# A change to a kernel

A Trainium2 kernel in Tile. Each change is traced through the code before it is run; then its result is given, and at the end why.

## The inputs

From the reference program:

~~~python
D_MODEL = 1024
BATCH = 1
SEQ = 1024
DEPTH = 2
CTX_LEN = 256
GRID_W = 64
D_MIX = D_MODEL
W_BR = D_MIX // 4
EPS = 1e-6
RW_HEAD = 64
RW_HEADS = W_BR // RW_HEAD
RW_DECAY_RANK = 64
RW_A_RANK = 64
RW_SHIFT = 3 * W_BR + 2 * RW_DECAY_RANK + 2 * RW_A_RANK
RW_COLS = RW_SHIFT + W_BR
RW_GN_EPS = 64e-5
S5_CH = 16
S5_GROUPS = W_BR // S5_CH
S5_P = 64
S5_COLS = 2 * W_BR
SSD_HEADDIM = 64
SSD_HEADS = W_BR // SSD_HEADDIM
SSD_NGROUPS = 2
SSD_N = 64
SSD_CONV = 5
SSD_CHUNK = 128
SSD_XBC = W_BR + 2 * SSD_NGROUPS * SSD_N
SSD_COLS = SSD_XBC + 2 * SSD_HEADS + W_BR
GLA_HEADS = 4
GLA_DK = (W_BR // 2) // GLA_HEADS
GLA_DV = W_BR // GLA_HEADS
GLA_RANK = 16
GLA_TAU = 16.0
GLA_CHUNK = 64
GLA_COLS = 2 * GLA_HEADS * GLA_DK + W_BR + 2 * GLA_RANK + W_BR
N_IN = RW_COLS + S5_COLS + SSD_COLS + GLA_COLS
kernel_name = 'hybrid_parallel_heads_rwkv7_s5_ssd_gla_dit'
_first_inputs = setup_inputs
_narrow_inputs = setup_inputs
~~~

The reference program's inputs, by name, type and shape:

~~~text
x: float32 [1, 1024, 1024]
c: float32 [1, 1024]
ctx: float32 [1, 256, 1024]
c_ctx: float32 [1024]
ada_w: float32 [2, 1024, 3072]
ada_b: float32 [2, 3072]
norm_pre: float32 [2, 1024]
norm_post: float32 [2, 1024]
w_in: float32 [2, 1024, 3368]
w_out: float32 [2, 1024, 1024]
rw_mu: float32 [2, 1024]
rw_w0: float32 [2, 2, 256]
rw_w2: float32 [2, 2, 64, 256]
rw_a0: float32 [2, 2, 256]
rw_a2: float32 [2, 2, 64, 256]
rw_kk: float32 [2, 256]
rw_ka: float32 [2, 256]
rw_rk: float32 [2, 4, 64]
rw_ln_w: float32 [2, 256]
rw_ln_b: float32 [2, 256]
s5_a_re: float32 [2, 2, 16, 64]
s5_a_im: float32 [2, 2, 16, 64]
s5_log_dt: float32 [2, 2, 16]
s5_b_re: float32 [2, 2, 16, 64, 16]
s5_b_im: float32 [2, 2, 16, 64, 16]
s5_c_re: float32 [2, 2, 16, 16, 64]
s5_c_im: float32 [2, 2, 16, 16, 64]
s5_d: float32 [2, 256]
s5_glu_w: float32 [2, 256, 256]
s5_glu_b: float32 [2, 256]
ssd_conv_w: float32 [2, 5, 512]
ssd_conv_b: float32 [2, 512]
ssd_dt_bias: float32 [2, 2, 4]
ssd_a_log: float32 [2, 2, 4]
ssd_d: float32 [2, 4]
ssd_norm: float32 [2, 256]
gla_g2: float32 [2, 2, 16, 128]
gla_gb: float32 [2, 2, 128]
gla_norm: float32 [2, 256]
~~~

## The kernel

This version passes the check below. Parts that the changes do not touch are left out, as marked.

~~~python
import functools
import itertools
import math
from contextlib import ExitStack
import numpy as np
import concourse.bass as bass
import concourse.tile as tile
from concourse import mybir
F32 = mybir.dt.float32
F32R = mybir.dt.float32r
I32 = mybir.dt.int32
AF = mybir.ActivationFunctionType
OP = mybir.AluOpType
PSUM = bass.MemoryType.PSUM
DRAM = bass.MemoryType.DRAM
L = 2
TX = 1024
TC = 256
NT = TX + TC
D = 1024
KD = D // 128
TS = NT + 8
EPS = 1e-6
GN_EPS = 64e-5
RWC = math.exp(-0.5)
XBLK = [(256, 512), (768, 512), (0, 256)]
BLK = [(0, 256), (256, 512), (768, 512)]
RW0, S50, SD0, GL0 = 0, 1280, 1792, 2568
def _r(a, n):
    return list(range(a, a + n))
CH_TILES = {
# ... lines 32 to 42 left out
TOK_TILES = {
    "gv": _r(GL0 + 256, 256), "gg": _r(GL0 + 544, 256), "sz": _r(SD0 + 520, 256),
}
W_SLOTS = []
# ... lines 47 to 51 left out
W_IDX = {s: i for i, s in enumerate(W_SLOTS)}
PAR = {}
# ... lines 54 to 59 left out
NPAR = _o
MAT = {}
# ... lines 62 to 65 left out
NMAT = _o
# ... lines 67 to 72 left out
CON, ACON, RCON = {}, {}, {}
# ... lines 74 to 80 left out
def width(d):
    return sum(w for _, w in d.values())
def constants():
    cs = [np.zeros((128, width(d)), np.float32) for d in (CON, ACON, RCON)]
    def put(n, a):
        for c, d in zip(cs, (CON, ACON, RCON)):
            if n in d:
                o, w = d[n]
                c[:, o:o + w] = np.asarray(a, np.float32).reshape(128, w)
# ... lines 90 to 118 left out
def _cols(v):
    return np.ascontiguousarray(np.asarray(v).reshape(-1, 128).T)
# ... lines 121 to 142 left out
        def put(n, v):
            o, c = PAR[n]
            par[l][:, o:o + c] = np.asarray(v).reshape(128, c)
# ... lines 146 to 165 left out
        def putm(n, v):
            o, c = MAT[n]
            mat[l][:, o:o + c] = v.reshape(128, c)
# ... lines 169 to 178 left out
        def puts(n, v):
            o, c = S5P[n]
            s5p[l][:v.shape[0], o:o + c] = v.reshape(v.shape[0], c)
# ... lines 182 to 191 left out
PA = dict(pc=2, ps=3, pz=1, pj=2)
PS = dict(px=2, pu=1, p5=1, pi=1, pb=2, ps=1)
PC = dict(pn=2, pj=5)
NT_, NQ_, NH_ = (8,11,6)
ORDER = (3, 2, 4, 1, 0)
SJ = (3,5,6,7,9,10,11)
MO = 'pgsr'
RL = ('sm rp rl hp tp qp|re rx', 're hp tp qp rx|rp sm rl')
CL = ('oy oo ob|oa', 'oa oy oo|ob')
RA = "pvpv"
AA = "ppvv"
EG = dict(bk="aa", ad="pppp", dg="aaaa", bb="pp", b0="p", b1="v", tk="pp", am="p", ar="vp", sp="p", bt="aa")
RN = (3, 2, 10)
NF = 2
WB = (4, 4)
G1 = ("misc gk", "misc gk")
LE = "vvvv"
AL = "hp sm rp tp qp"
class K:
    def __init__(self, nc, tc, A, es):
        self.nc, self.tc, self.A = nc, tc, A
        self.cp = es.enter_context(tc.tile_pool(name="cp", bufs=1))
        self.con = self.cp.tile([128, width(CON)], F32, name="con")
        nc.sync.dma_start(out=self.con, in_=A["con"])
        self.dr = es.enter_context(tc.tile_pool(name="dr", bufs=1, space=DRAM))
        self.yd = [self.dr.tile([D, NT], F32, name=f"yd{l}") for l in range(L)]
        self.hd = self.dr.tile([D, NT], F32, name="hd")
        self.s5t, self.md, self.pars = {}, {}, {}
    def c(self, n):
        if n in CON:
            o, w = CON[n]
            return self.con[:, o:o + w]
        o, w = (RCON if self.rwkv else ACON)[n]
        return self.pcon[:, o:o + w]
    def load_con(self, rwkv):
        self.rwkv = rwkv
        d, n = (RCON, "rcon") if rwkv else (ACON, "acon")
        self.pcon = self.S(n, [128, width(d)])
        self.nc.sync.dma_start(out=self.pcon, in_=self.A[n])
        a, b = (MAT["w2"][0], NMAT) if rwkv else (0, MAT["w2"][0])
        self.mat, self.mat0 = self.S(n + "m", [128, b - a]), a
        self.nc.sync.dma_start(out=self.mat, in_=self.A["mat"][self.l, :, a:b])
    def pools(self, es, nts=0, nq=0, nh=0, left=(), right=(), **psum):
        self.npsum, self.nt, self.nq, self.nh = psum, nts, nq, nh
        pool = lambda n, **kw: es.enter_context(self.tc.tile_pool(name=n, bufs=1, reuse_waits="tile", **kw))
        for side, names in (("left", left), ("right", right)):
            for n in names:
                setattr(self, n, pool(n, side=side))
        self.where = {}
        self.pp = {t: pool("p_" + t, space=PSUM) for t in psum}
    def T(self, name, shape=(128, NT), dt=F32):
        return self.tp.tile(list(shape), dt, name=name, tag="T", bufs=self.nt)
    def Q(self, name, shape=(128, 512), dt=F32):
        return self.qp.tile(list(shape), dt, name=name, tag="Q", bufs=self.nq)
    def H(self, name, shape=(128, 4, 160), dt=F32):
        return self.hp.tile(list(shape), dt, name=name, tag="H", bufs=self.nh)
    def S(self, name, shape, dt=F32, bufs=1):
        return self.sm.tile(list(shape), dt, name=name, tag=name, bufs=bufs)
    def P(self, tag="ps"):
        return self.pp[tag].tile([128, 512], F32, name=tag, tag=tag, bufs=self.npsum[tag])
    def ring(self, name, shape, n):
        ts = [self.Q(name, shape) for _ in range(n)]
        for t in ts:
            self.nc.gpsimd.memset(t, 0.0)
        return itertools.cycle(ts)
    def put(self, out, in_):
        self.nc.scalar.dma_start(out=out, in_=in_)
    def mm(self, out, lhsT, rhs, start=True, stop=True):
        self.nc.tensor.matmul(out, lhsT, rhs, start=start, stop=stop, skip_group_check=True)
    def act(self, out, in_, f, bias=None, scale=None):
        kw = {}
        if bias is not None:
            kw["bias"] = bias
        if scale is not None:
            kw["scale"] = scale
        self.nc.scalar.activation(out=out, in_=in_, func=f, **kw)
    def tt(self, out, a, b, op, e="v"):
        (self.nc.vector if e == "v" else self.nc.gpsimd).tensor_tensor(out, a, b, op)
    def ts(self, out, a, s1, s2, op0, op1, e="v"):
        (self.nc.vector if e == "v" else self.nc.gpsimd).tensor_scalar(out, a, s1, s2, op0, op1)
    def stt(self, out, a, s, b, op0, op1):
        self.nc.vector.scalar_tensor_tensor(out, a, s, b, op0, op1)
    def load_par(self, l):
        self.pars[l] = self.cp.tile([128, NPAR], F32, name="par", tag="par", bufs=2)
        self.nc.sync.dma_start(out=self.pars[l], in_=self.A["par"][l])
    def p(self, n, i=0, w=1, l=None):
        o, c = PAR[n]
        return self.pars[self.l if l is None else l][:, o + i:o + i + w]
    def m(self, n):
        o, c = MAT[n]
        return self.mat[:, o - self.mat0:o - self.mat0 + c]
    def rsqrt(self, tag, in_, scale, eps):
        n, w = in_.shape[1], dict(qn=2, qs=5, qg=20).get(tag, 8)
        x, y, t = [self.cp.tile([128, w], F32, name=tag + v, tag=tag + v, bufs=2)[:, :n] for v in "xyt"]
        self.ts(x, in_, scale, eps, OP.mult, OP.add)
        self.ts(y.bitcast(I32), x.bitcast(I32), -0.5, 1597463007.0, OP.mult, OP.add)
        for _ in range(3):
            self.tt(t, y, y, OP.mult)
            self.stt(t, t, -0.5, x, OP.mult, OP.mult)
            self.stt(y, t, 1.5, y, OP.add, OP.mult)
        return y
    def head_norm(self, tag, ps, sq, scale, eps):
        n = sq.shape[1] // 128
        for j in range(n):
            self.mm(ps[:, 2 * j:2 * j + 2], sq[:, j * 128:(j + 1) * 128], self.c("bones")[:, ::64])
        y = self.rsqrt(tag, ps[:, :2 * n], scale, eps)
        for j in range(n):
            for h in range(2):
                self.mm(ps[64 * h:64 * h + 64, j * 128:(j + 1) * 128], y[:, 2 * j + h:2 * j + h + 1].to_broadcast([128, 64]), self.c("ident"))
    def y_out(self, Y, jobs, row, scale):
        for i in range(2):
            for j0 in range(jobs[0], jobs[-1] + 1, 4):
                js = [j for j in jobs if j0 <= j < j0 + 4]
                ps = self.P()
                for j in js:
                    self.nc.tensor.transpose(ps[:, (j - j0) * 128:(j - j0 + 1) * 128],
                                             Y[j // 5][:, j % 5, i * 128:(i + 1) * 128], self.c("ident"))
                n = 128 * len(js)
                yt = self.Q("yt")
                self.act(yt[:, :n], ps[:, :n], AF.Copy, scale=scale[i])
                self.put(self.yd[self.l][row + i * 128:row + (i + 1) * 128, j0 * 128:j0 * 128 + n], in_=yt[:, :n])
    def gla(self, src, outs):
        nc, c = self.nc, self.c
        t0 = 0 if outs else TC
        misc = src["misc"]
        ngb = self.S("ngb", [128, 2])
        self.ts(ngb, self.p("ggb", 0, 2), -1.0, None, OP.mult, OP.bypass)
        ES = []
        for d in range(2):
            e, s = self.T("g_e"), self.T("g_s")
            for b0, n in BLK:
# ... lines 323 to 325 left out
                self.act(s[:, b0:b0 + n], ps[:, :n], AF.Relu, bias=ngb[:, d:d + 1], scale=-1.0)
            ES.append((e, s))
        for e, s in ES:
            self.act(e, e, AF.Exp, scale=-1.0)
        for e, s in ES:
            self.act(e, e, AF.Ln, bias=c("one"))
            self.tt(s, s, e, OP.add, "p")
        qe, ke = [], []
        gall, gs = self.S("gall", [128, 2, 20, 4]), self.S("g_gs", [128, 2, 20])
        k, q = src["gk"], src["gq"]
        for d in range(2):
# ... lines 337 to 343 left out
            mid, last = (32, 63) if d == 0 else (31, 0)
            cm = self.S("g_cm", [128, 20], bufs=2)
            em = self.S("g_em", [128, 20], bufs=2)
            nc.vector.tensor_copy(cm, c3[:, :, mid])
            self.act(em, cm, AF.Exp, scale=-1.0 / 16)
# ... lines 349 to 351 left out
            self.act(e2, cs, AF.Exp, scale=1.0 / 16)
            g = gs[:, d]
            l3 = e1.rearrange("p (a b) -> p a b", b=64)[:, :, last]
            if d == 0:
                self.tt(g[:, 0:19], l3[:, 0:19], em[:, 1:20], OP.mult)
                nc.vector.tensor_copy(g[:, 19:20], l3[:, 19:20])
            else:
                self.tt(g[:, 0:3], l3[:, 3:0:-1], em[:, 2::-1], OP.mult)
                self.tt(g[:, 3:4], l3[:, 0:1], em[:, 19:20], OP.mult)
                self.tt(g[:, 4:19], l3[:, 19:4:-1], em[:, 18:3:-1], OP.mult)
                nc.vector.tensor_copy(g[:, 19:20], l3[:, 4:5])
            self.tt(gall[:, d], g.unsqueeze(2).to_broadcast([128, 20, 4]),
                    c("bm4").unsqueeze(1).to_broadcast([128, 20, 4]), OP.mult)
            self.tt(e2, k, e2, OP.mult, "p")
            self.stt(e1[:, t0:], q[:, t0:], 32.0 ** -0.5, e1[:, t0:], OP.mult, OP.mult)
            qe.append(e1)
            ke.append(e2)
        V = src["gv"]
        kring = self.ring("g_kp", [128, 2, 2, 128], 2)
        pring = self.ring("g_pa", [128, 4, 128], 2)
        Y = [self.T("g_Y", [128, 5, 256]) for _ in range(2)]
        St = Sp = None
        for s in range(20):
            ch = [s, 3 - s if s < 4 else 23 - s]
            jb = [x // 2 for x in ch]
            if s % 2 == 0:
                kp = next(kring)
                ps = self.P()
                for d in range(2):
                    nc.tensor.transpose(ps[:, d * 128:(d + 1) * 128], ke[d][:, jb[d] * 128:(jb[d] + 1) * 128], c("ident"))
                p3 = ps[:, :256].rearrange("p (a b) -> p a b", a=2)
                nc.scalar.copy(kp[0:64, :, 0, :], p3[0:64])
                nc.vector.tensor_copy(kp[64:128, :, 1, :], p3[64:128])
                first = s == 0 if s < 4 else s < 12
                if first and (outs or s >= 4):
                    for j in (jb if jb[0] != jb[1] else jb[:1]):
                        self.gla_pair(j, qe, ke, next(pring), V, Y)
            if s > 0 and (outs or s >= 4):
                ps = self.P("pc")[:, :256]
                for d in range(2):
                    r = 64 * (ch[d] % 2)
                    self.mm(ps[r:r + 64], qe[d][:, ch[d] * 64:(ch[d] + 1) * 64], St[:, d, :])
                for d in range(2):
                    j, r = jb[d], 64 * (ch[d] % 2)
                    y = Y[j // 5][r:r + 64, j % 5, :]
                    self.tt(y, ps[r:r + 64], y, OP.add)
            if s == 19:
                break
            ps = self.P("pc")[:, :128]
            for d in range(2):
                j, r = jb[d], ch[d] % 2
                for h in range(4):
                    self.mm(ps[32 * h:32 * h + 32, d * 64:(d + 1) * 64], kp[:, d, r, 32 * h:32 * h + 32], V[j // 5][:, j % 5, h * 64:(h + 1) * 64])
            cur = ps.rearrange("p (d v) -> p d v", d=2)
            Sd = self.S("g_Sd", [128, 2, 64], bufs=2)
            if Sp is not None:
                self.tt(Sd, cur, Sp, OP.add)
                cur = Sd
            Sn = self.Q("g_S", [128, 2, 256])
            self.tt(Sn.rearrange("p d (h v) -> p d h v", h=4), cur.unsqueeze(2).to_broadcast([128, 2, 4, 64]),
                    gall[:, :, s, :].unsqueeze(3).to_broadcast([128, 2, 4, 64]), OP.mult)
            self.tt(Sd, cur, gs[:, :, s:s + 1].to_broadcast([128, 2, 64]), OP.mult)
            Sp = Sd
            St = Sn
        jobs = list(range(0 if outs else 2, 10))
        gg = src["gg"]
        for h in range(2):
            a = max(jobs[0] - h * 5, 0)
            n = 5 - a
            y4 = Y[h][:, a:, :].rearrange("p j (h v) -> p (j h) v", h=4)
            sq = self.T("g_sq", [128, 5, 256])
            s4 = sq[:, a:, :].rearrange("p j (h v) -> p (j h) v", h=4)
            self.tt(s4, y4, y4, OP.mult, "p")
            ss = self.S("g_ss", [128, 20], bufs=2)
            nc.vector.tensor_reduce(ss[:, :4 * n], s4, mybir.AxisListType.X, OP.add)
            rs = self.rsqrt("qg", ss[:, :4 * n], 1.0 / 64, EPS)
            self.tt(y4, y4, rs.unsqueeze(2).to_broadcast([128, 4 * n, 64]), OP.mult)
            self.tt(Y[h][:, a:, :], Y[h][:, a:, :], gg[h][:, a:, :], OP.mult, "p")
        self.y_out(Y, jobs, 768, [self.p("glan", i) for i in range(2)])
    def gla_pair(self, j, qe, ke, pa, V, Y):
        nc, c = self.nc, self.c
        pm = []
        halves = [slice(0, 64), slice(64, 128)]
        for d in range(2):
            qb = self.Q("g_qb", [128, 4, 128])
            self.tt(qb, qe[d][:, j * 128:(j + 1) * 128].unsqueeze(1).to_broadcast([128, 4, 128]),
                    c("bm4").unsqueeze(2).to_broadcast([128, 4, 128]), OP.mult, "p")
            ps = self.P()[:, :256]
            for h in halves:
                self.mm(ps[h], ke[d][:, j * 128 + h.start:j * 128 + h.stop], qb[:, :, h])
            z = self.Q("g_P", [128, 4, 64])
            nc.gpsimd.memset(z, 0.0)
            nc.vector.copy_predicated(z, c("gmF" if d == 0 else "gmB").bitcast(I32).unsqueeze(1).to_broadcast([128, 4, 64]),
                                      ps.rearrange("p (a b) -> p a b", b=64))
            pm.append(z)
        for h in halves:
            self.tt(pa[h, :, h], pm[0][h], pm[1][h], OP.add, "p")
        ps = self.P()
        for h in range(4):
            self.mm(ps[:, h * 64:(h + 1) * 64], pa[:, h, :], V[j // 5][:, j % 5, h * 64:(h + 1) * 64])
        nc.scalar.copy(Y[j // 5][:, j % 5, :], ps[:, :256])
    def ssd(self, src, outs):
        nc, c = self.nc, self.c
        jobs = list(range(0 if outs else 2, 10))
        sx = {}
        for i, nm in ((2, "sB"), (3, "sC"), (0, "sx0"), (1, "sx1")):
# ... lines 458 to 466 left out
        x0, x1, B, C = [sx[n] for n in ("sx0", "sx1", "sB", "sC")]
        st = self.Q("s_st")[:, :256]
        nc.sync.dma_start(out=st, in_=self.A["stri"])
        stri = self.S("stri", [128, 2, 128], F32R)
        nc.scalar.copy(stri.rearrange("p d s -> p (d s)"), st)
        ps = self.P()
        misc = src["misc"]
        for j in range(10):
            self.mm(ps[:, j * 8:(j + 1) * 8], misc[:, j * 128:(j + 1) * 128], c("ident")[:, 32:40])
        dt = self.S("s_dt", [128, 10, 8])
        la = self.S("s_la", [128, 10, 8])
        t = self.S("s_t", [128, 10, 8])
        p3 = ps[:, 0:80].rearrange("p (a b) -> p a b", b=8)
        self.tt(dt, p3, self.p("dtb", 0, 8).unsqueeze(1).to_broadcast([128, 10, 8]), OP.add)
        self.act(t, dt, AF.Abs)
        self.act(t, t, AF.Exp, scale=-1.0)
        self.act(t, t, AF.Ln, bias=c("one"))
        self.stt(dt, dt, 0.0, t, OP.max, OP.add)
        ea = self.S("s_ea", [128, 8])
        self.act(ea, self.p("alog", 0, 8), AF.Exp)
        self.stt(la, dt, -1.0, ea.unsqueeze(1).to_broadcast([128, 10, 8]), OP.mult, OP.mult)
        lah, lal = self.S("s_lah", [128, 10, 8], F32R), t
        nc.scalar.copy(lah, la)
        self.tt(lal, la, lah.bitcast(F32), OP.subtract)
        lap = (lah.bitcast(F32), lal)
        ps = self.P()
        pv = ps[:, 0:240].rearrange("p (k d a b) -> p k d a b", k=3, d=2, b=4)
        for d in range(2):
            for kk, m in enumerate((c("tri" + "FB"[d]), stri[:, d].bitcast(F32), c("ones"))):
                self.mm(pv[:, kk, d], m, la[:, :, d * 4:(d + 1) * 4])
        ex = self.S("s_ex", [128, 3, 2, 10, 4])
        self.act(ex.rearrange("p k d a b -> p (k d a b)"), ps[:, 0:240], AF.Exp)
        sw = self.S("s_sw", [128, 2, 10, 4])
        dt2 = dt.rearrange("p a (d b) -> p d a b", d=2)
        self.tt(sw, ex[:, 1], dt2, OP.mult)
        xt = [self.T("s_xt", [128, 5, 256]) for _ in range(2)]
        Bt = self.T("s_Bt", [128, 10, 128])
        for j in range(10):
            ps = self.P()
            for i, t in enumerate((x0, x1, B)):
                nc.tensor.transpose(ps[:, i * 128:(i + 1) * 128], t[:, j * 128:(j + 1) * 128], c("ident"))
            nc.scalar.copy(xt[j // 5][:, j % 5, :], ps[:, 0:256])
            nc.vector.tensor_copy(Bt[:, j, :], ps[:, 256:384])
        Y = [self.T("s_Y", [128, 5, 256]) for _ in range(2)]
        cring = self.ring("s_cp", [128, 2, 128], 2)
        sring = self.ring("s_S", [128, 2, 256], 2)
        dc = self.S("s_dc", [128, 2, 10, 2])
        for g in range(2):
            a, h = slice(64 * g, 64 * g + 64), slice(2 * g, 2 * g + 2)
            nc.scalar.copy(dc[a, 0], ex[a, 2, 0, :, h])
            nc.scalar.copy(dc[a, 1, 0:2], ex[a, 2, 1, 1::-1, h])
            nc.scalar.copy(dc[a, 1, 2:10], ex[a, 2, 1, 9:1:-1, h])
        St = Sp = None
        for s in range(10):
            tl = [s, 1 - s if s < 2 else 11 - s]
            if (s == 0 or 2 <= s < 6) and (outs or s >= 2):
                for j in tl:
                    self.ssd_pair(j, B, C, next(cring), xt, stri, lap, dt, Y)
            if s > 0 and (outs or s >= 2):
                ps = self.P("pc")
                for d in range(2):
                    self.mm(ps[:, d * 256:(d + 1) * 256], C[:, tl[d] * 128:(tl[d] + 1) * 128], St[:, d, :])
                yt = self.Q("s_yt", [128, 2, 256])
                for d in range(2):
                    j = tl[d]
                    y = Y[j // 5][:, j % 5]
                    self.tt(yt[:, d].rearrange("p (h v) -> p h v", h=4), ps[:, d * 256:(d + 1) * 256].rearrange("p (h v) -> p h v", h=4),
                            ex[:, 0, d, j].unsqueeze(2).to_broadcast([128, 4, 64]), OP.mult)
                    self.tt(y, y, yt[:, d], OP.add, "p")
            if s == 9:
                break
            ps = self.P("pc")
            xw = self.Q("s_xw", [128, 2, 4, 64])
            for d in range(2):
                j = tl[d]
                self.tt(xw[:, d], xt[j // 5][:, j % 5, :].rearrange("p (h v) -> p h v", h=4),
                        sw[:, d, j, :].unsqueeze(2).to_broadcast([128, 4, 64]), OP.mult, "p")
                for g in range(2):
                    self.mm(ps[64 * g:64 * g + 64, d * 128:(d + 1) * 128], Bt[:, j, 64 * g:64 * g + 64],
                            xw[:, d, 2 * g:2 * g + 2].rearrange("p a b -> p (a b)"))
            p3 = ps[:, :256].rearrange("p (d h v) -> p d h v", d=2, h=2)
            Sc = self.S("s_Sc", [128, 2, 2, 64], bufs=2)
            if Sp is None:
                nc.vector.tensor_copy(Sc, p3)
            else:
                self.tt(Sc, Sp, dc[:, :, s].unsqueeze(3).to_broadcast([128, 2, 2, 64]), OP.mult)
                self.tt(Sc, p3, Sc, OP.add)
            Sn = next(sring)
            for g in range(2):
                a = slice(64 * g, 64 * g + 64)
                nc.scalar.copy(Sn[a, :, 128 * g:128 * g + 128].rearrange("p d (h v) -> p d h v", h=2), Sc[a])
            St, Sp = Sn, Sc
        sz = src["sz"]
        for h in range(2):
            a = max(jobs[0] - h * 5, 0)
            n = 5 - a
            y = Y[h][:, a:, :]
            self.tt(y, y, sz[h][:, a:, :], OP.mult, "p")
            sq = self.T("s_sq", [128, 5, 256])
            self.tt(sq[:, a:, :], y, y, OP.mult, "p")
            ss = self.S("s_ss", [128, 5], bufs=2)
            nc.vector.tensor_reduce(ss[:, :n], sq[:, a:, :], mybir.AxisListType.X, OP.add)
            rs = self.rsqrt("qs", ss[:, :n], 1.0 / 256, EPS)
            self.tt(y, y, rs.unsqueeze(2).to_broadcast([128, n, 256]), OP.mult)
        self.y_out(Y, jobs, 512, [self.p("ssdn", i) for i in range(2)])
    def ssd_pair(self, j, B, C, cp, xt, stri, lap, dt, Y):
        nc, c = self.nc, self.c
        cj = C[:, j * 128:(j + 1) * 128]
        nc.scalar.copy(cp[0:64, 0, :], cj[0:64])
        nc.scalar.copy(cp[64:128, 1, :], cj[64:128])
        pc = self.P()
        self.mm(pc[:, :256], B[:, j * 128:(j + 1) * 128], cp.rearrange("p g t -> p (g t)"))
        ps = self.P()
        for d in range(2):
            tri = c("tri" + "FB"[d]).unsqueeze(1).to_broadcast([128, 4, 128])
            for i, v in enumerate(lap):
                t = self.Q("s_ls", [128, 4, 128], F32R)
                self.tt(t, tri, v[:, j, d * 4:(d + 1) * 4].unsqueeze(2).to_broadcast([128, 4, 128]), OP.mult, LE[2 * d + i])
                self.mm(ps, stri[:, d], t.rearrange("p h t -> p (h t)"), d + i == 0, d + i == 2)
        sg = self.Q("s_sg", [128, 4, 128])
        self.act(sg.rearrange("p a b -> p (a b)"), ps, AF.Exp)
        dm = self.Q("s_dm", [128, 4, 128])
        for h in range(4):
            self.act(dm[:, h], c("triB"), AF.Copy, scale=dt[:, j, 4 + h:5 + h])
            self.stt(dm[:, h], c("triF"), dt[:, j, h:h + 1], dm[:, h], OP.mult, OP.add)
        cb = pc[:, :256].rearrange("p (g t) -> p g t", g=2).unsqueeze(2).to_broadcast([128, 2, 2, 128])
        g4 = lambda t: t.rearrange("p (g r) t -> p g r t", g=2)
        self.tt(g4(dm), cb, g4(dm), OP.mult)
        self.tt(sg, sg, dm, OP.mult, "p")
        xj = xt[j // 5][:, j % 5, :]
        ps = pc[:, 256:]
        for h in range(4):
            self.mm(ps[:, h * 64:(h + 1) * 64], sg[:, h, :], xj[:, h * 64:(h + 1) * 64])
        y = Y[j // 5][:, j % 5]
        h4 = lambda t: t.rearrange("p (h v) -> p h v", h=4)
        self.tt(h4(y), h4(xj), self.p("ssdd", 0, 4).unsqueeze(2).to_broadcast([128, 4, 64]), OP.mult, "p")
        self.tt(y, ps, y, OP.add)
    def cmul(self, o_r, o_i, a_r, a_i, b_r, b_i, tmp, e="vv", conj=False):
        self.tt(o_r, a_r, b_r, OP.mult, e[0])
        self.tt(tmp[0], a_i, b_i, OP.mult, e[0])
        self.tt(o_r, o_r, tmp[0], OP.add if conj else OP.subtract, e[0])
        self.tt(o_i, a_i, b_r, OP.mult, e[1])
        self.tt(tmp[-1], a_r, b_i, OP.mult, e[1])
        self.tt(o_i, o_i, tmp[-1], OP.subtract if conj else OP.add, e[1])
    def s5_prep(self, l):
# ... lines 612 to 616 left out
        def par(n):
            o, w = S5P[n]
            return z0[:, NT - cut + o:][:, :w] if o < cut else z2[:, NT - NS5P + o:][:, :w]
        at = {id(z): 0 for z in (z0, z1, z2)}
        def sm(z, *shape):
            n = math.prod(shape)
            o = at[id(z)]
            at[id(z)] = o + n
            v = z[:, o:o + n]
            return v if len(shape) == 1 else v.rearrange("p (a b) -> p a b", b=shape[1])
        dt, x, y, n_, r, si, sh, ex, th, s2, co, em1, mk, t0, t1 = [sm(z0, 16) for _ in range(15)]
# ... lines 628 to 686 left out
        def gb(a):
            return a.unsqueeze(2).to_broadcast([128, 16, 16])
# ... lines 689 to 711 left out
        st = [self.dr.tile([128, 8, 640], F32, name=f"s5t{l}{q}") for q in range(4)]
        kd = [self.dr.tile([16, 4, 272], F32, name=f"s5k{l}{q}") for q in range(4)]
        md = [self.dr.tile([8, 16, 4, 128], F32, name=f"s5m{l}{q}") for q in range(4)]
        self.s5t[l] = (st, md)
        for q in range(4):
            gs = slice(q * 4, q * 4 + 4)
            def put(i, t):
                f = t.rearrange("p a b -> p (a b)")
                nc.sync.dma_start(out=st[q][:, i, :f.shape[1]], in_=f)
# ... lines 721 to 723 left out
            W = [self.H(f"z_w{i}", sh4) for i in range(2)]
# ... lines 725 to 729 left out
                    nc.tensor.transpose(ps[:, g * 128:(g + 1) * 128], W[i][:, g].rearrange("p s c -> p (s c)"), c("ident"))
# ... lines 731 to 733 left out
            O = [self.H(f"z_o{i}", sh4) for i in range(2)]
# ... lines 735 to 783 left out
    def s5_jobs(self, outs):
# ... lines 785 to 789 left out
        yq = [self.dr.tile([8, 16, 8, 160], F32, name=f"yq{l}{hh}") for hh in range(2)]
        y = []
        def quarter(q):
            self.s5_quarter(self.fd[f"u{q // 2}"], q, st[q], md[q], yq[q // 2], c0, nk)
        def gelu(hh):
            yp = self.T("z_yp", [128, 8, 160])
            for g in range(8):
                nc.sync.dma_start(out=yp[g * 16:(g + 1) * 16, :, c0:], in_=yq[hh][:, :, g, c0:].rearrange("t c k -> c t k"))
            y.append(self.T("z_yy"))
            self.act(y[-1].rearrange("p (k t) -> p k t", t=8)[:, c0:], yp[:, :, c0:].rearrange("p t k -> p k t"), AF.Gelu_apprx_tanh)
# ... lines 800 to 816 left out
        jobs = {}
        P = functools.partial
        for at, f in zip(SJ, (P(quarter, 0), P(quarter, 1), P(gelu, 0), P(quarter, 2), P(quarter, 3), P(gelu, 1), gate)):
            jobs.setdefault(at, []).append(f)
        return jobs
    def s5_quarter(self, ud, q, st, md, yq, c0, nk):
        nc = self.nc
        g0 = q % 2 * 4
        def get(i, w=160):
            t = self.H("z_st", [128, 4, w])
            nc.sync.dma_start(out=t.rearrange("p a b -> p (a b)"), in_=st[:, i, :4 * w])
            return t
# ... lines 829 to 831 left out
        B = []
        for i in range(2):
            W = get(i, 128)
# ... lines 835 to 854 left out
        Z = [t0, B[1]]
# ... lines 856 to 863 left out
        X = []
# ... lines 865 to 872 left out
        M = self.H("z_M", [128, 4, 128])
        nc.sync.dma_start(out=M, in_=md.rearrange("s c g f -> (s c) g f"))
        O = [get(2 + i, 128) for i in range(2)]
# ... lines 876 to 886 left out
    def R(self, name, shape, bufs=1, dt=F32):
        return self.rpool(name).tile(list(shape), dt, name=name, tag=name, bufs=bufs)
    def rpool(self, name):
        return getattr(self, self.where.get(name, "rp"))
    def rzero(self, name, shape, n):
        if name not in self.rz:
            pool = self.rpool(name)
            ts = [pool.tile(list(shape), F32, name=f"{name}{i}", tag=f"{name}{i}", bufs=1) for i in range(n)]
            for t in ts:
                self.nc.gpsimd.memset(t, 0.0)
            self.rz[name] = itertools.cycle(ts)
        return next(self.rz[name])
    def copy(self, e, o, i):
        if e == "p":
            self.pcopy(o, i)
        else:
            (self.nc.scalar.copy if e == "a" else self.nc.vector.tensor_copy)(o, i)
    def pcopy(self, o, i):
        self.ts(o, i, 1.0, 0.0, OP.mult, OP.add, "p")
    def rm_put(self, i, t, a=0, b=NT):
        self.nc.sync.dma_start(out=self.rm[a // 128:b // 128, :, i, :].rearrange("k p t -> p k t"),
                               in_=t.rearrange("p (k t) -> p k t", t=128))
    def rw_proj(self, n, hi, lo, outs):
# ... lines 910 to 912 left out
        W = self.weights(n)
# ... lines 914 to 956 left out
            def norm():
                ps = self.P("pj")[:, :m]
                self.head_norm("qk", ps, sq, 1.0, EPS)
                self.stt(sq, o, self.kkh[:, hp:hp + 1], ps, OP.mult, OP.mult)
                self.rm_put(RM[n] + 2, sq, b0, b0 + m)
            self.lates.append(norm)
    def late(self):
        for f in self.lates:
            f()
        self.lates.clear()
    def rw(self, outs, side={}):
# ... lines 968 to 981 left out
        self.ks, self.yt = {}, {}
        S = None
        Ws = [dict(w=w, bi=[w, 1 - w if w < 2 else 11 - w], need=outs or w >= 2) for w in range(10)]
        for i in range(10 + 4):
            with ExitStack() as es:
                for st in ORDER:
                    k = i - st
                    if 0 <= k < 10:
                        W = Ws[k]
# ... lines 991 to 998 left out
                        elif st == 3:
                            S = self.rw_chain(W, S)
# ... lines 1001 to 1006 left out
    def rw_first(self, W, d):
        b = W["bi"][d]
        other = b if d == 1 else (1 - b if b < 2 else 11 - b)
        return other > W["w"]
    def rw_elem(self, W):
        nc, c = self.nc, self.c
        bi, sc, need = W["bi"], self.rsc, W["need"]
        X = []
# ... lines 1015 to 1041 left out
        PM = self.R("r_PM", [128, 2, 4], 4)
# ... lines 1043 to 1046 left out
        AR = self.R("r_AR", [128, 2, 2, 2, 2, 64], 4)
        BK = self.R("r_BK", [128, 4, 2, 2, 64], 1)
# ... lines 1049 to 1072 left out
    def rw_pair(self, W):
        nc, c = self.nc, self.c
        AR, BK, PM = W["AR"], W["BK"], W["PM"]
        A = self.R("r_A", [128, 2, 4, 2, 128], 3)
# ... lines 1077 to 1100 left out
                nc.tensor.transpose(ps[:, u * 128:(u + 1) * 128], BK[:, u, s].rearrange("p k t -> p (k t)"), c("ident"))
            self.copy(EG["bt"][s], Bt[:, s].rearrange("p u f -> p (u f)"), ps)
        A8 = A.rearrange("p s u h f -> p (s u) h f")
        AD = self.R("r_Ad", [128, 8, 32], 1)
# ... lines 1105 to 1109 left out
    def rw_inv(self, W):
# ... lines 1111 to 1117 left out
        N = Nt.rearrange("p (b f) -> p b f", b=2)[:, :, :512].rearrange("p b (i j) -> p b i j", j=32)
        X = Xt.rearrange("p (b f) -> p b f", b=2)[:, :, :128].rearrange("p b (i r) -> p b i r", r=8)
# ... lines 1120 to 1126 left out
        DT = self.R("r_DT", [128, 32, 8], 2)
        nc.vector.transpose(DT.rearrange("p (r d) u -> p r (d u)", d=4), Xt[:, :256].rearrange("p (i r) -> p r i", r=8))
        DN = self.R("r_DN", [128, 8, 32], 2)
        nc.vector.transpose(DN, DT.rearrange("p c u -> p u c"))
        qs = [slice(32 * q, 32 * q + 32) for q in range(4)]
        ps = self.P("pi")[:, :256].rearrange("p (u c) -> p u c", c=32)
# ... lines 1133 to 1137 left out
        ps = self.P("pi")[:, :256].rearrange("p (u c) -> p u c", c=32)
# ... lines 1139 to 1142 left out
        DN = self.R("r_DN", [128, 8, 32], 2)
        nc.vector.transpose(DN, DT.rearrange("p c u -> p u c"))
        TT = self.rzero("r_TT", [128, 8, 64], 2)
# ... lines 1146 to 1152 left out
        ps = self.P("pi")[:, :256].rearrange("p (u c) -> p u c", c=32)
# ... lines 1154 to 1158 left out
        ps = self.P("pi")[:, :256].rearrange("p (u c) -> p u c", c=32)
# ... lines 1160 to 1165 left out
    def rw_vals(self, W):
        nc, c = self.nc, self.c
        UV = self.rzero("r_UV", [128, 2, 4, 128], 1)
        ps = self.P("pi")
# ... lines 1170 to 1177 left out
                nc.tensor.transpose(ps[:, (d * 2 + hp) * 128:(d * 2 + hp + 1) * 128], v[:, hp], c("ident"))
# ... lines 1179 to 1182 left out
    def rw_chain(self, W, S):
# ... lines 1184 to 1189 left out
        for s in range(2):
            last = w == 9 and s == 1
            X = self.P("px").rearrange("p (u f) -> p u f", u=4)
# ... lines 1193 to 1230 left out
            S = Sn
# ... lines 1232 to 1236 left out
        b, first, yw = min(bi), self.rw_first(W, 0), W["yw"]
        ps = self.P().rearrange("p (s a d t) -> p s a d t", s=2, a=2, d=2)
# ... lines 1239 to 1262 left out
        ps = self.P()
# ... lines 1264 to 1266 left out
        ps = self.P()
# ... lines 1268 to 1271 left out
        ps = self.P()
# ... lines 1273 to 1280 left out
    def ada_in(self):
        self.sc = self.cp.tile([128, 16], F32, name="a_c", tag="a_c", bufs=1)
        self.nc.sync.dma_start(out=self.sc, in_=self.A["cT"])
        self.act(self.sc, self.sc, AF.Silu)
    def adas(self, l):
        for a in ((l, 1), (l + 1, 0), (l + 1, 1)):
            yield from self.ada(*a)
    def ada(self, l, part, bank="pz", ring=("a_w", 2)):
        nc, sc = self.nc, self.sc
        nn, nt = (2, 2) if part == 0 else (1, 4)
        md = self.cp.tile([128, nn, 8, 2], F32, name=f"md{part}", tag=f"md{part}", bufs=2)
# ... lines 1292 to 1345 left out
    def norm(self, sqs, tag):
        ps = self.P(tag)
        for j in range(2):
            for q, s in enumerate(sqs):
                self.mm(ps[:, j:j + 1], s[:, j * 128:(j + 1) * 128], self.c("ones")[:, 0:1], q == 0, q == len(sqs) - 1)
        y = self.rsqrt("qn", ps[:, :2], 1.0 / D, EPS)
        ps = ps[:, 256:]
        for j in range(2):
            self.mm(ps[:, j * 128:(j + 1) * 128], y[:, j:j + 1].to_broadcast([128, 128]), self.c("ident"))
        return ps
    def split(self, stage, name, shape, bufs, src, e="v"):
        hi, lo = [self.R(name + s, shape, bufs, F32R) for s in "hl"]
        n = shape[1] // 512
        for i in range(n):
            v = slice(i * 512, (i + 1) * 512)
            w = self.R(stage, [128, 512], 2)
            self.nc.sync.dma_start(out=w, in_=src[:, v])
            self.nc.scalar.copy(hi[:, v], w)
            self.tt(lo[:, v], w, hi[:, v].bitcast(F32), OP.subtract, e)
        return hi, lo
    def wload(self, name, half):
        return [self.split("i_w", "i_w", [128, 512], WB[self.l], self.A["win"][self.l, W_IDX[(name, half)], :, g * 512:(g + 1) * 512]) for g in range(2)]
    def weights(self, name):
        return [[w.rearrange("p (k m) -> p k m", k=4) for w in x] for x in self.wload(name, 0)]
    def proj_ps(self, ws, hi, lo, n):
        ps = self.P("pj")[:, :n]
        i = 0
        for g in range(2):
            for q, x in ((0, hi), (0, lo), (1, hi)):
                for k in range(4 * g, 4 * g + 4):
                    self.mm(ps, ws[g][q][:, k % 4], x[:, k], i == 0, i == 3 * KD - 1)
                    i += 1
        return ps
    def proj(self, names, hi, lo, t0=0):
        nc, l = self.nc, self.l
        names = names.split()
        W = [self.weights(name) for name in names]
        for name in names:
            if name in ("u0", "u1"):
                self.fd[name] = self.dr.tile([8, 16, 8, 160], F32, name=f"f_{name}{l}")
            elif not name.startswith("rwg"):
                self.fd[name] = self.dr.tile([128, NT], F32, name=f"f_{name}{l}")
# ... lines 1388 to 1407 left out
    def proj_tok(self, name, hi, lo, j0=0):
# ... lines 1409 to 1412 left out
        fd = self.fd[name] = self.dr.tile([10, 128, 256], F32, name=f"f_{name}{self.l}")
# ... lines 1414 to 1446 left out
    def out_proj(self, l, h, dst, hi=None, lo=None):
# ... lines 1448 to 1450 left out
        W = []
# ... lines 1452 to 1506 left out
    def hn_tiles(self, es, side):
        hn = es.enter_context(self.tc.tile_pool(name="hn", bufs=1, side=side, reuse_waits="tile"))
        return [[hn.tile([128, KD, n], F32R, name=f"{s}{b}", tag=f"{s}{b}", bufs=1) for b, (_, n) in enumerate(BLK)] for s in ("hi", "lo")]
    def project(self, l, hi, lo, h):
        outs = l == 0
        t0 = 0 if outs else TC
        self.l, self.fd, self.lates = l, {}, []
        self.rm = self.dr.tile([10, 128, 12, 128], F32, name=f"rm{l}")
# ... lines 1515 to 1534 left out
            def gla():
                if G1[l] == "misc gk":
                    self.proj("gq", hi, lo, t0)
                self.proj_tok("gv", hi, lo)
                self.proj_tok("gg", hi, lo, t0 // 128)
                self.gla(Lazy(self, t0), outs)
            def ssd():
                for n in ("sB", "sC", "sx0", "sx1"):
                    self.proj(n, hi, lo)
                self.proj_tok("sz", hi, lo, t0 // 128)
                self.ssd(Lazy(self, t0), outs)
            def rw():
                for n in ("k0", "k1", "wl", "al", "r0", "r1", "v0", "v1"):
                    self.rw_proj(n, hi, lo, outs)
                    next(pieces, None)
# ... lines 1550 to 1558 left out
RM = {n: i for i, n in enumerate(("k0", "k1", "kk0", "kk1", "wl", "al", "r0", "r1", "v0", "v1", "rwg0", "rwg1"))}
class Lazy:
    def __init__(self, k, t0):
        self.k, self.t0, self.got = k, t0, {}
    def __getitem__(self, n):
        if n not in self.got:
            self.got[n] = self.k.load(n, self.t0 if n in ("gq", "gg", "sz") else 0)
        return self.got[n]
# ... lines 1567 to 1586 left out
def kernel(**inputs):
    import concourse.bacc as bacc
    from concourse.bass_utils import run_bass_kernel_spmd
    a = prep(inputs)
    nc = bacc.Bacc("TRN2", target_bir_lowering=False, num_devices=1)
    A = {n: nc.dram_tensor("in_" + n, v.shape, mybir.dt.from_np(v.dtype), kind="ExternalInput").ap() for n, v in a.items()}
    out = nc.dram_tensor("out_0", [D, TX], F32, kind="ExternalOutput").ap()
    with tile.TileContext(nc, schedule_with_timeline_sim=True) as tc:
        body(nc, tc, A, out)
    r = run_bass_kernel_spmd(nc, [{"in_" + n: v for n, v in a.items()}], core_ids=[0])
    return np.ascontiguousarray(r.results[0]["out_0"].T).reshape(1, TX, D)
~~~

## The check

Each version is built for the chip and then run in the instruction-level simulator with its race detector on. The run must end, and the outputs must be finite and agree with the reference within bounds. A version can fail by a data race, a semaphore race, a deadlock, NaN or inf, wrong values, a read of memory that it has not written, or a refusal by the build. The simulator fills memory that was never written with NaN and refuses most reads of bytes that still belong to an earlier tile. Tile gives a tile its slot at its first write; tiles of one tag take their slots in the order in which the code first writes them, while other ready work may be reordered; a deadlock over slots is found when the kernel is built.

## Change 1, to the kernel above

~~~diff
--- before.py
+++ after.py
@@ -331,7 +331,7 @@
             self.act(e, e, AF.Ln, bias=c("one"))
             self.tt(s, s, e, OP.add, "p")
         qe, ke = [], []
-        gall, gs = self.S("gall", [128, 2, 20, 4]), self.S("g_gs", [128, 2, 20])
+        gs = self.S("g_gs", [128, 2, 20])
         k, q = src["gk"], src["gq"]
         for d in range(2):
             e, cs = ES[d]
@@ -354,65 +354,45 @@
             l3 = e1.rearrange("p (a b) -> p a b", b=64)[:, :, last]
             if d == 0:
                 self.tt(g[:, 0:19], l3[:, 0:19], em[:, 1:20], OP.mult)
-                nc.vector.tensor_copy(g[:, 19:20], l3[:, 19:20])
             else:
                 self.tt(g[:, 0:3], l3[:, 3:0:-1], em[:, 2::-1], OP.mult)
                 self.tt(g[:, 3:4], l3[:, 0:1], em[:, 19:20], OP.mult)
                 self.tt(g[:, 4:19], l3[:, 19:4:-1], em[:, 18:3:-1], OP.mult)
-                nc.vector.tensor_copy(g[:, 19:20], l3[:, 4:5])
-            self.tt(gall[:, d], g.unsqueeze(2).to_broadcast([128, 20, 4]),
-                    c("bm4").unsqueeze(1).to_broadcast([128, 20, 4]), OP.mult)
+            nc.vector.memset(g[:, 19:20], 0.0)
             self.tt(e2, k, e2, OP.mult, "p")
             self.stt(e1[:, t0:], q[:, t0:], 32.0 ** -0.5, e1[:, t0:], OP.mult, OP.mult)
             qe.append(e1)
             ke.append(e2)
         V = src["gv"]
-        kring = self.ring("g_kp", [128, 2, 2, 128], 2)
         pring = self.ring("g_pa", [128, 4, 128], 2)
-        Y = [self.T("g_Y", [128, 5, 256]) for _ in range(2)]
-        St = Sp = None
-        for s in range(20):
-            ch = [s, 3 - s if s < 4 else 23 - s]
-            jb = [x // 2 for x in ch]
-            if s % 2 == 0:
-                kp = next(kring)
-                ps = self.P()
-                for d in range(2):
-                    nc.tensor.transpose(ps[:, d * 128:(d + 1) * 128], ke[d][:, jb[d] * 128:(jb[d] + 1) * 128], c("ident"))
-                p3 = ps[:, :256].rearrange("p (a b) -> p a b", a=2)
-                nc.scalar.copy(kp[0:64, :, 0, :], p3[0:64])
-                nc.vector.tensor_copy(kp[64:128, :, 1, :], p3[64:128])
-                first = s == 0 if s < 4 else s < 12
-                if first and (outs or s >= 4):
-                    for j in (jb if jb[0] != jb[1] else jb[:1]):
-                        self.gla_pair(j, qe, ke, next(pring), V, Y)
-            if s > 0 and (outs or s >= 4):
-                ps = self.P("pc")[:, :256]
-                for d in range(2):
-                    r = 64 * (ch[d] % 2)
-                    self.mm(ps[r:r + 64], qe[d][:, ch[d] * 64:(ch[d] + 1) * 64], St[:, d, :])
-                for d in range(2):
-                    j, r = jb[d], 64 * (ch[d] % 2)
-                    y = Y[j // 5][r:r + 64, j % 5, :]
-                    self.tt(y, ps[r:r + 64], y, OP.add)
-            if s == 19:
-                break
-            ps = self.P("pc")[:, :128]
+        St = [self.T("g_St", [128, 10, 2, 64]) for _ in range(2)]
+        step = lambda d, ch: ch if d == 0 else 3 - ch if ch < 4 else 23 - ch
+        for j in range(10):
+            ps = self.P()[:, :256]
             for d in range(2):
-                j, r = jb[d], ch[d] % 2
+                nc.tensor.transpose(ps[:, d * 128:(d + 1) * 128], ke[d][:, j * 128:(j + 1) * 128], c("ident"))
+            kt = self.Q("g_kt", [128, 2, 128])
+            nc.scalar.copy(kt.rearrange("p d f -> p (d f)"), ps)
+            ps = self.P("pc")[:, :256].rearrange("p (d r v) -> p d r v", d=2, r=2)
+            for d in range(2):
                 for h in range(4):
-                    self.mm(ps[32 * h:32 * h + 32, d * 64:(d + 1) * 64], kp[:, d, r, 32 * h:32 * h + 32], V[j // 5][:, j % 5, h * 64:(h + 1) * 64])
-            cur = ps.rearrange("p (d v) -> p d v", d=2)
-            Sd = self.S("g_Sd", [128, 2, 64], bufs=2)
-            if Sp is not None:
-                self.tt(Sd, cur, Sp, OP.add)
-                cur = Sd
-            Sn = self.Q("g_S", [128, 2, 256])
-            self.tt(Sn.rearrange("p d (h v) -> p d h v", h=4), cur.unsqueeze(2).to_broadcast([128, 2, 4, 64]),
-                    gall[:, :, s, :].unsqueeze(3).to_broadcast([128, 2, 4, 64]), OP.mult)
-            self.tt(Sd, cur, gs[:, :, s:s + 1].to_broadcast([128, 2, 64]), OP.mult)
-            Sp = Sd
-            St = Sn
+                    for r in range(2):
+                        q = slice(64 * r, 64 * r + 64)
+                        self.mm(ps[32 * h:32 * h + 32, d, r], kt[q, d, 32 * h:32 * h + 32], V[j // 5][q, j % 5, h * 64:(h + 1) * 64])
+            for d in range(2):
+                a = step(d, 2 * j)
+                b = a % 10
+                sl = slice(b, b + 2) if d == 0 else slice(b, b - 2 if b > 1 else None, -1)
+                o = St[a // 10][:, sl, d]
+                (nc.scalar.copy if d else nc.vector.tensor_copy)(o, ps[:, d])
+        for t in range(19):
+            o = St[t // 10][:, t % 10]
+            if t:
+                self.tt(o, o, St[(t - 1) // 10][:, (t - 1) % 10], OP.add)
+            self.tt(o, o, gs[:, :, t:t + 1].to_broadcast([128, 2, 64]), OP.mult)
+        Y = V
+        for j in range(0 if outs else 2, 10):
+            self.gla_pair(j, qe, ke, next(pring), Y, St, step)
         jobs = list(range(0 if outs else 2, 10))
         gg = src["gg"]
         for h in range(2):
@@ -428,7 +408,7 @@
             self.tt(y4, y4, rs.unsqueeze(2).to_broadcast([128, 4 * n, 64]), OP.mult)
             self.tt(Y[h][:, a:, :], Y[h][:, a:, :], gg[h][:, a:, :], OP.mult, "p")
         self.y_out(Y, jobs, 768, [self.p("glan", i) for i in range(2)])
-    def gla_pair(self, j, qe, ke, pa, V, Y):
+    def gla_pair(self, j, qe, ke, pa, Y, St, step):
         nc, c = self.nc, self.c
         pm = []
         halves = [slice(0, 64), slice(64, 128)]
@@ -446,10 +426,19 @@
             pm.append(z)
         for h in halves:
             self.tt(pa[h, :, h], pm[0][h], pm[1][h], OP.add, "p")
-        ps = self.P()
+        ps = self.P("pc")
+        y = Y[j // 5][:, j % 5]
         for h in range(4):
-            self.mm(ps[:, h * 64:(h + 1) * 64], pa[:, h, :], V[j // 5][:, j % 5, h * 64:(h + 1) * 64])
-        nc.scalar.copy(Y[j // 5][:, j % 5, :], ps[:, :256])
+            self.mm(ps[:, h * 64:(h + 1) * 64], pa[:, h, :], y[:, h * 64:(h + 1) * 64], True, False)
+        for d in range(2):
+            for r in range(2):
+                ch = 2 * j + r
+                t = step(d, ch) - 1
+                if t >= 0:
+                    for h in range(4):
+                        q = slice(32 * h, 32 * h + 32)
+                        self.mm(ps[64 * r:64 * r + 64, h * 64:(h + 1) * 64], qe[d][q, ch * 64:(ch + 1) * 64], St[t // 10][q, t % 10, d], False, d == 1)
+        nc.scalar.copy(y, ps[:, :256])
     def ssd(self, src, outs):
         nc, c = self.nc, self.c
         jobs = list(range(0 if outs else 2, 10))
@@ -507,55 +496,48 @@
                 nc.tensor.transpose(ps[:, i * 128:(i + 1) * 128], t[:, j * 128:(j + 1) * 128], c("ident"))
             nc.scalar.copy(xt[j // 5][:, j % 5, :], ps[:, 0:256])
             nc.vector.tensor_copy(Bt[:, j, :], ps[:, 256:384])
-        Y = [self.T("s_Y", [128, 5, 256]) for _ in range(2)]
+        Y = xt
         cring = self.ring("s_cp", [128, 2, 128], 2)
-        sring = self.ring("s_S", [128, 2, 256], 2)
         dc = self.S("s_dc", [128, 2, 10, 2])
         for g in range(2):
             a, h = slice(64 * g, 64 * g + 64), slice(2 * g, 2 * g + 2)
             nc.scalar.copy(dc[a, 0], ex[a, 2, 0, :, h])
             nc.scalar.copy(dc[a, 1, 0:2], ex[a, 2, 1, 1::-1, h])
             nc.scalar.copy(dc[a, 1, 2:10], ex[a, 2, 1, 9:1:-1, h])
-        St = Sp = None
-        for s in range(10):
-            tl = [s, 1 - s if s < 2 else 11 - s]
-            if (s == 0 or 2 <= s < 6) and (outs or s >= 2):
-                for j in tl:
-                    self.ssd_pair(j, B, C, next(cring), xt, stri, lap, dt, Y)
-            if s > 0 and (outs or s >= 2):
-                ps = self.P("pc")
-                for d in range(2):
-                    self.mm(ps[:, d * 256:(d + 1) * 256], C[:, tl[d] * 128:(tl[d] + 1) * 128], St[:, d, :])
-                yt = self.Q("s_yt", [128, 2, 256])
-                for d in range(2):
-                    j = tl[d]
-                    y = Y[j // 5][:, j % 5]
-                    self.tt(yt[:, d].rearrange("p (h v) -> p h v", h=4), ps[:, d * 256:(d + 1) * 256].rearrange("p (h v) -> p h v", h=4),
-                            ex[:, 0, d, j].unsqueeze(2).to_broadcast([128, 4, 64]), OP.mult)
-                    self.tt(y, y, yt[:, d], OP.add, "p")
-            if s == 9:
-                break
+        step = lambda d, j: j if d == 0 else 1 - j if j < 2 else 11 - j
+        St = [self.T("s_St", [128, 5, 2, 2, 64]) for _ in range(2)]
+        for j in range(10):
             ps = self.P("pc")
             xw = self.Q("s_xw", [128, 2, 4, 64])
             for d in range(2):
-                j = tl[d]
                 self.tt(xw[:, d], xt[j // 5][:, j % 5, :].rearrange("p (h v) -> p h v", h=4),
                         sw[:, d, j, :].unsqueeze(2).to_broadcast([128, 4, 64]), OP.mult, "p")
                 for g in range(2):
                     self.mm(ps[64 * g:64 * g + 64, d * 128:(d + 1) * 128], Bt[:, j, 64 * g:64 * g + 64],
                             xw[:, d, 2 * g:2 * g + 2].rearrange("p a b -> p (a b)"))
-            p3 = ps[:, :256].rearrange("p (d h v) -> p d h v", d=2, h=2)
-            Sc = self.S("s_Sc", [128, 2, 2, 64], bufs=2)
-            if Sp is None:
-                nc.vector.tensor_copy(Sc, p3)
-            else:
-                self.tt(Sc, Sp, dc[:, :, s].unsqueeze(3).to_broadcast([128, 2, 2, 64]), OP.mult)
-                self.tt(Sc, p3, Sc, OP.add)
-            Sn = next(sring)
-            for g in range(2):
-                a = slice(64 * g, 64 * g + 64)
-                nc.scalar.copy(Sn[a, :, 128 * g:128 * g + 128].rearrange("p d (h v) -> p d h v", h=2), Sc[a])
-            St, Sp = Sn, Sc
+            for d in range(2):
+                t = step(d, j)
+                (nc.scalar.copy if d else nc.vector.tensor_copy)(St[t // 5][:, t % 5, d].rearrange("p h v -> p (h v)"), ps[:, d * 128:(d + 1) * 128])
+        for t in range(1, 9):
+            o, i = [St[u // 5][:, u % 5] for u in (t, t - 1)]
+            m = self.S("s_Sm", [128, 2, 2, 64], bufs=2)
+            self.tt(m, i, dc[:, :, t].unsqueeze(3).to_broadcast([128, 2, 2, 64]), OP.mult)
+            self.tt(o, o, m, OP.add)
+        for j in jobs:
+            self.ssd_pair(j, B, C, next(cring), xt, stri, lap, dt, Y)
+            ds = [d for d in range(2) if step(d, j) > 0]
+            ps = self.P("pc")
+            for d in ds:
+                for g in range(2):
+                    q = slice(64 * g, 64 * g + 64)
+                    self.mm(ps[:, d * 256 + g * 128:d * 256 + g * 128 + 128], C[q, j * 128:(j + 1) * 128], St[(step(d, j) - 1) // 5][q, (step(d, j) - 1) % 5, d].rearrange("p h v -> p (h v)"))
+            yt = self.Q("s_yt", [128, 2, 4, 64])
+            a, b = ds[0], ds[-1] + 1
+            self.tt(yt[:, a:b], ps.rearrange("p (d h v) -> p d h v", d=2, h=4)[:, a:b],
+                    ex[:, 0, a:b, j].unsqueeze(3).to_broadcast([128, b - a, 4, 64]), OP.mult)
+            y = Y[j // 5][:, j % 5]
+            for d in ds:
+                self.tt(y, y, yt[:, d].rearrange("p h v -> p (h v)"), OP.add, "p")
         sz = src["sz"]
         for h in range(2):
             a = max(jobs[0] - h * 5, 0)
~~~

### Trace

1. Hunks in order.
- `gla` head: `gall` is dropped; `g[:, 19:20]` is now a VectorE memset to 0.
- `gla` body: `kring`, `g_Y`, `g_Sd` and `g_S` go. New are two T tiles `g_St` [128,10,2,64], a Q tile `g_kt`, matmuls into a "pc" bank viewed as (d, r, v) with operands sliced at `q = slice(64*r, 64*r+64)`, a scan over t, and `Y = V`.
- `gla_pair`: the output bank is "pc"; four `start=True` matmuls, then accumulating matmuls with operands at `slice(32*h, 32*h+32)`; the result overwrites `y`.
- `ssd`: `Y = xt`, `sring` goes, two T tiles `s_St`, a scan, and per job matmuls with operands at `slice(64*g, 64*g+64)` into one "pc" bank.
- `ssd_pair` is unchanged but now receives `Y` equal to `xt`.

2. Is `gs` fully written? Columns 0..18 come from the `tt` lines, column 19 from the memset. The scan reads t = 0..18 only. Closed.

3. Slots of tag T (`NT_ = 8`). In `gla`, `g_Y` (2 tiles) is replaced by `g_St` (2 tiles of 1280 floats, equal to NT). `g_St` is released after the last `gla_pair`, before `g_sq` is needed, so the peak does not rise. In `ssd`, `s_St` replaces `s_Y` with the same size, 5·2·2·64 = 1280. No slot cycle appears.

4. Indices of the `St` copies in `gla`.
- d=0, j=0: a=0, slots 0..1 of `St[0]`. j=4: a=8, slots 8..9. j=9: a=18, `St[1]` slots 8..9.
- d=1, j=0: a=3, `slice(3,1,-1)` gives 3,2, which equals step(1,0)=3 and step(1,1)=2.
- d=1, j=1: a=1, `slice(1,None,-1)` gives 1,0.
- d=1, j=2: a=19, `St[1]` 9,8. j=6: a=11, `St[1]` 1,0. j=7: a=9, `St[0]` 9,8. j=9: a=5, `St[0]` 5,4.
All 20 steps are written for both d before the scan. The scan gives (cur + previous)·gs[t], the old recurrence for `Sd`.

5. The state matmuls in `gla`, first trip j=0, d=0, h=0:
`self.mm(ps[32*h:32*h+32, d, r], kt[q, d, 32*h:32*h+32], V[j // 5][q, j % 5, h*64:(h+1)*64])`.
- r=0: operands start at SBUF partition 0, K=64; output partitions 0..31, columns 0..63.
- r=1: operands start at partition 64, K=64; output partitions 0..31, columns 64..127 of the same `ps`.
`self.P("pc")` is [128,512] fp32, one 2 KiB bank. The Trainium skill, "TensorE: Matmul & The Clock Gate", states that the row tile follows the start partition of `lhsT` and `rhs`, and that matmuls in distinct row groups run concurrently, starting a few ns apart. So these two are row tiles 0 and 64 of one tiling, both on column tile 0.

6. Does anything order the pair? They are adjacent on TensorE, because `for r in range(2)` is the innermost loop. They share no bytes, and no instruction of another engine lies between them. Both read `kt` and `V`, which are ready before the first. Tile gives two TensorE instructions queue order only, and that does not cover different row tiles of one tiling mode writing one bank and quadrant; a PSUM tile for each row tile would avoid this. The Trainium skill, "PSUM — Partial Sum Buffer", states that two TensorE writes from different row tiles of one tiling mode into one bank and quadrant raise `PSUM_COLLISION`, measured at four or more fp32 columns; here each writes 64. In-order start and completion does not prevent overlap in time. The removed code avoided this: `kring` held zero-padded `kp`, so each matmul took all 128 partitions from row 0. The new pair is an unordered bank conflict, repeated for every h, d and j (8 pairs per j, j = 0..9, both layers).

7. Written-bits in that bank. Every matmul has `start=True` and nothing accumulates there, so clearing bits leaves the data alone. All 128 partitions × 256 columns are written before the copies. The two copies, VectorE for d=0 and ScalarE for d=1, read one bank; Tile serialises same-bank pairs of two engines within a tile, which closes that.

8. `gla_pair`, written-bits. For h = 0..3, `self.mm(ps[:, h*64:(h+1)*64], pa[:, h, :], y[...], True, False)` writes 128 partitions with `start=True`. Each clears the bits of the whole bank on all four quadrants, then sets its own columns.
- After h=0: bits set on columns 0..63. After h=1: only 64..127. After h=3: only 192..255.
- j=0, d=0, r=0: ch=0, t=-1, skipped. r=1: ch=1, t=0, `start=False` into partitions 64..127. Columns 0..191 have clear bits, so the intra-chunk term is overwritten for h = 0, 1, 2; only h=3 adds.
- d=1, r=0: t=2, overwrites columns 0..191 on partitions 0..63 in the same way.
`skip_group_check=True` in `mm` turns off the simulator's group check. Three of four GLA heads lose the intra-chunk term: finite wrong values, certain in every job.

9. `gla_pair`, row tiles. The accumulating matmuls take `qe[d][q, ...]` and `St[...][q, ...]` at partitions 0, 32, 64, 96 for h = 0..3, K=32, all writing `ps[64*r:64*r+64]` of one bank. That is four adjacent row tiles on the same two quadrants, the conflict of step 6 again. Starts at 0/32/64/96 are legal tile positions.

10. `Y = V`. All state matmuls read `V` earlier in program order than any `nc.scalar.copy(y, ps[:, :256])`, and Tile tracks the write-after-read. Job j reads only its own slice before overwriting it. With `outs` false, j = 0, 1 stay as V and the tail starts at `a = 2`. Safe.

11. `ssd`. step(1, j) maps 0→1, 1→0, 2→9, 9→2, its own inverse, matching the old `tl`. All ten steps are written for both d; the scan over t = 1..8 reproduces `Sp·dc[t] + p3`, and reads reach at most step−1 = 8. For j=0, `ds = [1]`, columns 256..511 are written and read; for j=1, `ds = [0]`. In `ssd_pair` the matmuls read `xj` before the in-place `tt(h4(y), h4(xj), ...)`, same layout, ordered by Tile. The output matmuls use `C[q, ...]` at partitions 0 and 64, K=64, each writing all 128 partitions of one "pc" bank in adjacent instructions: a third row-tile conflict.

12. The order of `gla` and `ssd` in `project` is left out; both contain the conflict, so the ranking does not depend on it.

13. Weighing. The row-tile bank conflict stands in the first state loop of `gla`, ahead of `gla_pair` in data order, and arises on every schedule since no semaphore separates the pair. The lost intra-chunk term of step 8 is also certain but shows only at the comparison of outputs, after the run. The forecast is a PSUM bank conflict reported as a data race; wrong values would follow if the conflict went unreported, and a refusal by the build is the remaining possibility.

Verdict before the run: it fails with a data race (chance of passing: 2 in 100).

### Result

The version failed with a data race.

~~~text
PsumBankConflict: PSUM bank conflict (core 0): PE WRITE(pc_2217) and the earlier PE WRITE(pc_2217) both use PSUM bank 0, partitions 0-31, and nothing orders them: the earlier instruction is PE instruction #1077 and engine PE is only synchronized with PE instructions through #1069. PSUM collision: two Tensor Engine matmuls from different row tiles (stationary operands at SBUF partitions 0 and 64, tiling mode 64x32) write the same PSUM bank quadrant (partitions 0-31 and 0-31) without ordering. The PE array runs different row tiles of one tiling mode concurrently; on trn2 this is NRT error 1004 (PSUM_COLLISION) at 4 or more fp32 columns per matmul and silently wrong sums at 1-2 columns.
Prior Instruction I-2218 :  PE Matmult wait:S[Activation_49]>=171 out=[dt.float32@pc_2217_set:[[512, 32], [1, 64]]] in=[dt.float32@l_gv_2202_set:[[1280, 64], [1, 64]], dt.float32@g_kt_2215_set:[[256, 64], [1, 32]]] start_tensor_calc=True stop_tensor_calc=True tile_size=(64, 32) tile_position=(0, 0) 
Current Instruction I-2219 :  PE Matmult out=[dt.float32@pc_2217_set+64:[[512, 32], [1, 64]]] in=[dt.float32@l_gv_2202_set+81920:[[1280, 64], [1, 64]], dt.float32@g_kt_2215_set+16384:[[256, 64], [1, 32]]] start_tensor_calc=True stop_tensor_calc=True tile_size=(64, 32) tile_position=(64, 0) 
~~~

## Trying a fix

Step 6 found it: I-2218 and I-2219 are its `r` pair, stationary operands at partitions 0 and 64, mode 64x32, unordered in `pc_2217`. Steps 9 and 11 name the other two places, step 8 the cleared bits. Here each row tile can be given its own bank; per-head banks also mend step 8.

~~~diff
--- before.py
+++ after.py
@@ -374,16 +374,13 @@
             kt = self.Q("g_kt", [128, 2, 128])
             nc.scalar.copy(kt.rearrange("p d f -> p (d f)"), ps)
-            ps = self.P("pc")[:, :256].rearrange("p (d r v) -> p d r v", d=2, r=2)
-            for d in range(2):
-                for h in range(4):
-                    for r in range(2):
-                        q = slice(64 * r, 64 * r + 64)
-                        self.mm(ps[32 * h:32 * h + 32, d, r], kt[q, d, 32 * h:32 * h + 32], V[j // 5][q, j % 5, h * 64:(h + 1) * 64])
-            for d in range(2):
-                a = step(d, 2 * j)
-                b = a % 10
-                sl = slice(b, b + 2) if d == 0 else slice(b, b - 2 if b > 1 else None, -1)
-                o = St[a // 10][:, sl, d]
-                (nc.scalar.copy if d else nc.vector.tensor_copy)(o, ps[:, d])
+            for r in range(2):
+                q = slice(64 * r, 64 * r + 64)
+                ps = self.P("pc")[:, :128].rearrange("p (d v) -> p d v", d=2)
+                for d in range(2):
+                    for h in range(4):
+                        self.mm(ps[32 * h:32 * h + 32, d], kt[q, d, 32 * h:32 * h + 32], V[j // 5][q, j % 5, h * 64:(h + 1) * 64])
+                for d in range(2):
+                    t = step(d, 2 * j + r)
+                    (nc.scalar.copy if d else nc.vector.tensor_copy)(St[t // 10][:, t % 10, d], ps[:, d])
         for t in range(19):
             o = St[t // 10][:, t % 10]
@@ -427,17 +424,16 @@
         for h in halves:
             self.tt(pa[h, :, h], pm[0][h], pm[1][h], OP.add, "p")
-        ps = self.P("pc")
         y = Y[j // 5][:, j % 5]
         for h in range(4):
-            self.mm(ps[:, h * 64:(h + 1) * 64], pa[:, h, :], y[:, h * 64:(h + 1) * 64], True, False)
-        for d in range(2):
-            for r in range(2):
-                ch = 2 * j + r
-                t = step(d, ch) - 1
-                if t >= 0:
-                    for h in range(4):
-                        q = slice(32 * h, 32 * h + 32)
-                        self.mm(ps[64 * r:64 * r + 64, h * 64:(h + 1) * 64], qe[d][q, ch * 64:(ch + 1) * 64], St[t // 10][q, t % 10, d], False, d == 1)
-        nc.scalar.copy(y, ps[:, :256])
+            ps = self.P("pc")[:, :64]
+            q = slice(32 * h, 32 * h + 32)
+            self.mm(ps, pa[:, h, :], y[:, h * 64:(h + 1) * 64], True, False)
+            for d in range(2):
+                for r in range(2):
+                    ch = 2 * j + r
+                    t = step(d, ch) - 1
+                    if t >= 0:
+                        self.mm(ps[64 * r:64 * r + 64], qe[d][q, ch * 64:(ch + 1) * 64], St[t // 10][q, t % 10, d], False, d == 1)
+            nc.scalar.copy(y[:, h * 64:(h + 1) * 64], ps)
     def ssd(self, src, outs):
         nc, c = self.nc, self.c
@@ -527,13 +523,13 @@
             self.ssd_pair(j, B, C, next(cring), xt, stri, lap, dt, Y)
             ds = [d for d in range(2) if step(d, j) > 0]
-            ps = self.P("pc")
-            for d in ds:
-                for g in range(2):
-                    q = slice(64 * g, 64 * g + 64)
-                    self.mm(ps[:, d * 256 + g * 128:d * 256 + g * 128 + 128], C[q, j * 128:(j + 1) * 128], St[(step(d, j) - 1) // 5][q, (step(d, j) - 1) % 5, d].rearrange("p h v -> p (h v)"))
             yt = self.Q("s_yt", [128, 2, 4, 64])
             a, b = ds[0], ds[-1] + 1
-            self.tt(yt[:, a:b], ps.rearrange("p (d h v) -> p d h v", d=2, h=4)[:, a:b],
-                    ex[:, 0, a:b, j].unsqueeze(3).to_broadcast([128, b - a, 4, 64]), OP.mult)
+            for g in range(2):
+                q, hs = slice(64 * g, 64 * g + 64), slice(2 * g, 2 * g + 2)
+                ps = self.P("pc")[:, :256]
+                for d in ds:
+                    self.mm(ps[:, d * 128:(d + 1) * 128], C[q, j * 128:(j + 1) * 128], St[(step(d, j) - 1) // 5][q, (step(d, j) - 1) % 5, d].rearrange("p h v -> p (h v)"))
+                self.tt(yt[:, a:b, hs], ps.rearrange("p (d h v) -> p d h v", d=2, h=2)[:, a:b],
+                        ex[:, 0, a:b, j, hs].unsqueeze(3).to_broadcast([128, b - a, 2, 64]), OP.mult)
             y = Y[j // 5][:, j % 5]
             for d in ds:
~~~

Each "pc" tile now receives small-row matmuls from one row tile only, and its reader releases it before reuse, so two slots suffice without a cycle. A head's `start=True` clears no other head's bits. The remaining risk is `gla_pair`, where a K=128 matmul and K=32 matmuls of another tiling mode accumulate in one bank, resting on queue order between modes. Likely enough to hold. Chance of passing: 80 in 100.

The patched version passed the check.

The pass confirms the per-row-tile banks and the rebuilt `gla_pair` in the simulator; the patched version was not run on a chip. It cures the fault. As before, a bank waits for its readers before reuse, but more "pc" tiles now pass through the slots, and the wide copies and the `ssd` multiply are split. No hunk was tested alone. Accumulating K=32 matmuls onto a K=128 result in one bank still rests on queue order.

## Why change 1 failed

The rule is in the message and in the Trainium skill, "PSUM — Partial Sum Buffer": different row tiles of one tiling mode must not write one bank and quadrant unordered. Each matmul of the reported pair writes 64 columns, above the four at which the error was measured, so a trn2 chip is expected to raise it too (not run). Before the change, zero-filled `kp` tiles from `kring`, the `gall` mask on `g_S` and the zero-filled `sring` let these matmuls contract over all 128 partitions from row 0.

The trace in hindsight. Steps 5 and 6 decided it, naming the reported pair, bank and quadrant. Step 12 declined to rest on the left-out order in `project`; the message shows a `gla` pair reported first. The run stopped there, so the faults of steps 8, 9 and 11 were not run alone. The patched version has none of them: each head, and each `g` in `ssd`, has its own "pc" tile. Its pass also supports, in the simulator, the slot and in-place checks of steps 3 and 10 and the step mapping of step 4, though the sliced copies there were replaced by one copy per step.

To carry over. When a change gives matmuls operands that are partition slices, list the start partition of each matmul's operands and the PSUM bank and quadrant of its output. Different row tiles of one tiling mode that write one bank and quadrant need something beyond queue order between them; otherwise give them separate PSUM tiles, different quadrants or full-partition operands.
